# A change to a kernel

A Trainium2 kernel in Tile. Each change is traced through the code before it is run; then its result is given, and at the end why.

## The inputs

From the reference program:

~~~python
D_MODEL = 1024
BATCH = 1
SEQ = 256
DEPTH = 2
CHUNK = 64
Q_BLOCK = 128
ROPE_THETA = 10000.0
EPS = 1e-6
A_HEADS = 4
A_HEAD_DIM = 64
A_WIDTH = A_HEADS * 2 * A_HEAD_DIM
B_HEADS = 8
B_HEAD_DIM = 64
B_WIDTH = B_HEADS * B_HEAD_DIM
IDX_HEADS = 4
IDX_DIM = 64
TOPK_MAX = 256
C_HEADS = 8
C_HEAD_DIM = 64
C_WIDTH = C_HEADS * C_HEAD_DIM
C_LEFT_CHUNKS = 8
REL_CLIP = 256
N_EXPERTS = 16
N_GROUPS = 4
EXPERTS_PER_GROUP = N_EXPERTS // N_GROUPS
TOP_K = 2
D_FF_EXPERT = 512
N_BRANCHES = 3
IN_SIZES = (
    A_WIDTH, A_WIDTH, A_WIDTH,
    B_WIDTH, B_HEAD_DIM, B_HEAD_DIM,
    IDX_HEADS * IDX_DIM, IDX_DIM, IDX_HEADS,
    C_WIDTH, C_WIDTH, C_WIDTH,
    N_BRANCHES * D_MODEL,
)
IN_COLS = sum(IN_SIZES)
kernel_name = "hybrid_gated_diff_dsa_chunkband_grouped_moe"
~~~

The reference program's inputs, by name, type and shape:

~~~text
x: float32 [1, 256, 1024]
c: float32 [1, 1024]
positions: int32 [1, 256]
norm1_g: float32 [2, 1024]
norm2_g: float32 [2, 1024]
w_mod: float32 [2, 1024, 6144]
b_mod: float32 [2, 6144]
w_in: float32 [2, 1024, 7108]
lambda_q1: float32 [2, 64]
lambda_k1: float32 [2, 64]
lambda_q2: float32 [2, 64]
lambda_k2: float32 [2, 64]
a_norm_g: float32 [2, 128]
c_rel_bias: float32 [2, 8, 513]
w_branch_a: float32 [2, 512, 1024]
w_branch_b: float32 [2, 512, 1024]
w_branch_c: float32 [2, 512, 1024]
w_out: float32 [2, 1024, 1024]
router_w: float32 [1024, 16]
router_b: float32 [16]
exp_w1: float32 [2, 16, 1024, 512]
exp_w3: float32 [2, 16, 1024, 512]
exp_w2: float32 [2, 16, 512, 1024]
final_g: float32 [1024]
~~~

## The kernel

This version passes the check below. Parts that the changes do not touch are left out, as marked.

~~~python
import math
from contextlib import ExitStack
import numpy as np
import concourse.bass as bass
import concourse.tile as tile
from concourse import mybir
from concourse.masks import make_identity
F32 = mybir.dt.float32
F32R = mybir.dt.float32r
BF16 = mybir.dt.bfloat16
I32 = mybir.dt.int32
AF = mybir.ActivationFunctionType
# ... lines 13 to 16 left out
L = 2
D = 1024
T = 256
KT = D // 128
# ... lines 21 to 43 left out
HEAVY = list(range(3, 8))
HEAVY_W = [-(-(2 * T // (i + 1)) // 8) * 8 for i in HEAVY]
HEAVY_OFF = [sum(HEAVY_W[:j]) for j in range(len(HEAVY))]
HEAVY_GROUPS = [[0, 1], [2, 3, 4]]
LIGHT_OFF = sum(HEAVY_W)
# ... lines 49 to 61 stand in the diff
        self.nc = tc.nc
# ... lines 63 to 69 stand in the diff
        self.n_names = 0
    def nm(self, s):
        self.n_names += 1
        return f"{s}{self.n_names}"
    def psum(self, tag):
        return self.ps.tile([128, 512], F32, tag=tag, name=self.nm(tag), bufs={"mm": 3, "t": 2, "y": 3}[tag])
    def t(self, pool, shape, dt, tag, bufs=1):
        return pool.tile(shape, dt, tag=tag, name=self.nm(tag), bufs=bufs)
    def add(self, key, src, n=512, block=None, split=True):
        u = Unit(key, src, n, block)
        self.stream.append(u)
# ... lines 81 to 93 stand in the diff
        for u in self.stream:
            if u.key == key:
                assert u.tile is not None, key
# ... lines 97 to 103 stand in the diff
        if i >= len(self.preps):
            return False
        u = self.preps[i]
        if u.tile is None:
            return False
        nc = self.nc
        if u.halves is None:
            u.halves = []
        src = u.tile[:, 2 * h:2 * h + 2, :u.n]
        hi = self.t(self.ring, [128, 2, 512], F32R, "hi", HALF_BUFS)
        lo = self.t(self.ring, [128, 2, 512], F32R, "lo", HALF_BUFS)
        nc.scalar.copy(hi[:, :, :u.n], src)
        nc.vector.tensor_sub(lo[:, :, :u.n], src, hi[:, :, :u.n].bitcast(F32))
        u.halves.append((hi, lo))
        self.prep_at += 1
        if h == 1:
            self.release(u)
        return True
    def split_to(self, u, h, ahead=2):
        want = 2 * self.preps.index(u) + h
        while self.prep_at <= want:
            assert self.prep_one(), u.key
        while self.prep_at <= want + ahead:
            if not self.prep_one():
                break
        return u.halves[h]
    def prologue(self):
        nc, g, a = self.nc, self.g, self.a
        t = self.t
        self.sm = t(g, [128, SM_W], F32, "sm")
        nc.sync.dma_start(self.sm, a["smalls"])
        S = {k: self.sm[:, o:e] for k, (o, e) in SM.items()}
# ... lines 136 to 148 stand in the diff
            nc.vector.memset(self.ones, 1.0)
            self.ones_bf = t(g, [128, 128], BF16, "onesbf")
            nc.vector.memset(self.ones_bf, 1.0)
            self.tri = t(g, [128, 128], BF16, "tri")
            nc.vector.memset(self.tri, 1.0)
            nc.gpsimd.affine_select(self.tri, self.tri, pattern=[[1, 128]], compare_op=ALU.is_gt,
                                    fill=0.0, base=0, channel_multiplier=-1)
            self.slot = t(g, [128, 128], F32, "slot")
            nc.gpsimd.iota(self.slot, pattern=[[1, 128]], base=-1024, channel_multiplier=0,
# ... lines 158 to 169 left out
            nc.vector.tensor_add(self.sel, self.ident[:, 0:16], self.ident[:, 32:48])
            nc.vector.tensor_add(self.sel, self.sel, self.ident[:, 64:80])
            nc.vector.tensor_add(self.sel, self.sel, self.ident[:, 96:112])
            cs = t(pro, [128, 8], F32, "cs")
            nc.scalar.activation(cs, S["c"], AF.Silu)
# ... lines 175 to 213 left out
        self.mod = [t(g, [128, 6, 8], F32, f"mod{l}") for l in range(L)]
        self.scale = [[t(g, [128, 8], F32, f"sc{l}{j}") for j in range(2)] for l in range(L)]
    def mod_matmul(self, l, c):
        nc = self.nc
        acc = self.psum("mm")
        for h in range(2):
            u = self.raw(("mod", l, c, h))
            for q in range(4):
                nc.tensor.matmul(acc[32 * q:32 * q + 32], self.cact[:, 4 * h + q, :], u.tile[:, q, :],
                                 start=(h == 0), stop=(h == 1), tile_position=(0, 32 * q), skip_group_check=True)
            self.release(u)
        sb = self.t(self.g, [128, 512], F32, "modsb", 1)
        nc.scalar.copy(sb, acc)
        return sb
    def mod_finish(self, l, c, sb):
        nc = self.nc
        tp = self.psum("t")
        for b in range(4):
            nc.tensor.transpose(tp[:, 128 * b:128 * b + 128], sb[:, 128 * b:128 * b + 128], self.ident)
        j, k0 = divmod(4 * c, 8)
        out = self.mod[l][:, j, k0:k0 + 4]
        nc.vector.tensor_reduce(out, tp.rearrange("p (b q r) -> p b q r", b=4, q=4)[:, :, :, 0], axis=AX.X, op=ALU.add)
        o = SM["bmod"][0] + 48 * l + 4 * c
        nc.vector.tensor_add(out, out, self.sm[:, o:o + 4])
        if j in (1, 4):
            o = SM["n1" if j == 1 else "n2"][0] + 8 * l + k0
            nc.vector.scalar_tensor_tensor(self.scale[l][j // 4][:, k0:k0 + 4], out, 1.0, self.sm[:, o:o + 4],
                                           op0=ALU.add, op1=ALU.mult)
    def mod_chunk(self, l, c):
        self.mod_finish(l, c, self.mod_matmul(l, c))
    def sum_squares(self, acc, k):
        nc = self.nc
        sq = self.t(self.g, [128, T], F32, "uv", 2)
        nc.scalar.activation(sq, self.xT[:, k], AF.Square)
        nc.tensor.matmul(acc[:, :T], self.ones, sq, start=(k == 0), stop=(k == KT - 1))
    def rstd(self, acc):
        nc = self.nc
        std = self.t(self.g, [128, T], F32, "std")
        nc.scalar.activation(std, acc[:, :T], AF.Sqrt, bias=self.eps, scale=1.0 / D)
        nc.vector.reciprocal(std, std)
# ... lines 254 to 261 stand in the diff
            sh = shift[:, k:k + 1]
            if keep is None:
                nc.scalar.activation(self.uh[:, k], v, AF.Identity, bias=sh)
                nc.vector.scalar_tensor_tensor(self.ul[:, k], v, sh, self.uh[:, k].bitcast(F32),
# ... lines 266 to 271 stand in the diff
            u = self.raw((*key, h))
            for q in range(2):
                hi, lo = self.split_to(u, q)
                for tt in range(2):
                    o = outs[tt][:, :u.n]
                    for k in range(2):
                        kk = 4 * h + 2 * q + k
                        uh = self.uh[:, kk, 128 * tt:128 * tt + 128]
                        ul = self.ul[:, kk, 128 * tt:128 * tt + 128]
                        nc.tensor.matmul(o, uh, hi[:, k, :u.n], start=(kk == 0), stop=False)
                        nc.tensor.matmul(o, uh, lo[:, k, :u.n], start=False, stop=False)
                        nc.tensor.matmul(o, ul, hi[:, k, :u.n], start=False, stop=(kk == 7))
            yield
    def by_channel(self, key, outs, mh, ml):
        nc = self.nc
        for h in range(2):
            u = self.raw((*key, h))
            for q in range(2):
                hi, lo = self.split_to(u, q)
                for b in range(4):
                    o = outs[b // 2][:, T * (b % 2):T * (b % 2) + T]
                    cs = slice(128 * b, 128 * b + 128)
# ... lines 294 to 315 left out
    def to_channels(self, r, dst, tt):
        nc = self.nc
        tp = self.psum("t")
# ... lines 319 to 323 left out
        for tt in range(2):
# ... lines 325 to 333 left out
        for tt in range(2):
# ... lines 335 to 343 left out
    def scores(self, qt, q, blocks, k, kblock):
# ... lines 345 to 347 left out
        for j, b in enumerate(blocks):
            for r in range(2):
                rows = slice(64 * r, 64 * r + 64)
# ... lines 351 to 373 left out
    def top(self, qt, rounds):
# ... lines 375 to 377 left out
        for _ in range(rounds):
# ... lines 379 to 385 left out
    def softmax(self, br, qt, blocks, s):
# ... lines 387 to 393 left out
        for r in range(2):
            sv = s[r].rearrange("p (j k) -> p j k", j=nj)
            pv = p[:, r].rearrange("p (j k) -> p j k", j=nj)
            if br == "A":
# ... lines 398 to 400 left out
                src, scale = sv, 0.125
            else:
# ... lines 403 to 409 left out
                src, scale = pv, 1.0
# ... lines 411 to 425 left out
    def turn(self, br, p):
        nc = self.nc
        pT = self.t(self.w, [128, 2, 512], F32, "pT")
        for r in range(1 if br == "A" else 2):
            tp = self.psum("t")
# ... lines 431 to 434 left out
    def values(self, br, qt, blocks, pT):
# ... lines 436 to 440 left out
        for j, b in enumerate(blocks):
            js = slice(128 * j, 128 * j + 128)
# ... lines 443 to 474 left out
    def turn_a(self):
# ... lines 476 to 478 left out
        for qt in range(2):
            tp = self.psum("t")
            for b in range(4):
                nc.tensor.transpose(tp[:, 128 * b:128 * b + 128], self.oA[qt][:, 128 * b:128 * b + 128], self.ident)
            tv = tp.rearrange("p (b q) -> p b q", b=4)
# ... lines 484 to 487 left out
    def branch(self, br, c, first, last):
# ... lines 489 to 491 left out
        halves = [self.split_to(u, 0, 3), self.split_to(u, 1)]
# ... lines 493 to 511 left out
    def mixers(self, l):
# ... lines 513 to 517 left out
        after = {}
# ... lines 519 to 522 left out
        held = {}
# ... lines 524 to 527 left out
        def post(c):
            outs = held[c]
# ... lines 530 to 570 left out
        def job(name, br, qt, blocks, s0):
# ... lines 572 to 577 left out
            at(s0 + 3, lambda: self.values(br, qt, blocks, state.pop(name)))
# ... lines 579 to 586 left out
        at(12, lambda: setattr(self, "oA", [t(w, [128, 512], F32, "rope", 2) for _ in range(2)]))
# ... lines 588 to 594 left out
        mods = self.mod_plan[l]
        step = 0
        for i, c in enumerate(order):
            held[c] = [self.psum("mm") for _ in range(2)]
            gen = (self.by_token if c in ("bi", "bq", "aq", "ak", "av", "cv") else
                   lambda key, outs: self.by_channel(key, outs, self.uh, self.ul))(("in", l, c), held[c])
            for _ in gen:
                last = step == step_of[c] + 1
                if last:
# ... lines 604 to 611 stand in the diff
        def drain():
            for s in sorted(done):
                for fn in after[s]:
                    fn()
        if done:
# ... lines 617 to 619 left out
        self.acc = "B"
# ... lines 621 to 624 left out
        for c in ("gC0", "gC1"):
            outs = [self.psum("mm") for _ in range(2)]
            for _ in self.by_channel(("in", l, c), outs, self.uh, self.ul):
                pass
            if c == "gC0":
                self.sg["C"] = t(w, [128, KT, T], F32, "sg", 2)
            for d in range(2):
                k = 4 * int(c[2]) + 2 * d
                nc.scalar.activation(self.sg["C"][:, k:k + 2], outs[d].rearrange("p (e t) -> p e t", e=2), AF.Sigmoid)
        self.mh = t(self.g, [128, KT, T], F32R, "uh")
        self.ml = t(self.g, [128, KT, T], F32R, "ul")
        self.branch("C", 0, False, True)
        self.branch("C", 1, False, True)
        acc = self.psum("y")
        for oc in range(2):
            outs = [self.psum("mm") for _ in range(2)]
            for _ in self.by_channel(("out", l, oc), outs, self.mh, self.ml):
                pass
            for b in range(4):
                k = 4 * oc + b
                nc.vector.scalar_tensor_tensor(self.xT[:, k], outs[b // 2][:, T * (b % 2):T * (b % 2) + T],
# ... lines 646 to 652 stand in the diff
        rw = S["rw"].rearrange("p (k e) -> p k e", k=KT)
        lt = self.psum("mm")
        for k in range(KT):
            q = k % 4
            nc.tensor.matmul(lt[32 * q:32 * q + 32, :T], rw[:, k], rows[:, k], start=(k < 4), stop=(k >= 4),
                             tile_position=(0, 32 * q), skip_group_check=True)
        lts = t(e, [128, T], F32, "lts")
        nc.scalar.copy(lts, lt[:, :T])
# ... lines 661 to 666 stand in the diff
        nc.vector.tensor_add(sel, aff, S["rb"].unsqueeze(1).to_broadcast([128, 2, 16]))
        s4 = sel.rearrange("p a (g i) -> p (a g) i", i=4)
# ... lines 669 to 672 left out
        grp = t(e, [128, 8], F32, "grp")
        nc.vector.tensor_reduce(grp, pair, axis=AX.X, op=ALU.max)
        gv = grp.rearrange("p (a g) -> p a g", a=2)
# ... lines 676 to 679 left out
        nc.vector.tensor_tensor(rank, rank, self.down16[:, 0:4].unsqueeze(1).to_broadcast([128, 2, 4]), op=ALU.mult)
        nc.vector.tensor_reduce(best, rank, axis=AX.X, op=ALU.max)
        nc.vector.tensor_tensor(rank, rank, best.unsqueeze(2).to_broadcast([128, 2, 4]), op=ALU.not_equal)
        nc.vector.tensor_scalar(rank, rank, NEG, None, op0=ALU.mult)
        nc.vector.tensor_tensor(s4, s4, rank.rearrange("p a g -> p (a g)").unsqueeze(2).to_broadcast([128, 8, 4]),
                                op=ALU.add)
        m8 = t(e, [128, 2, 8], F32, "em8")
        mask = t(e, [128, 2, 16], F32, "mask")
        for tt in range(2):
            nc.vector.max(m8[:, tt], sel[:, tt])
        nc.vector.memset(m8[:, :, 2:8], -NEG)
# ... lines 691 to 696 stand in the diff
        for tt in range(2):
            nc.tensor.matmul(cnt[:, :16], self.ones_bf, maskb[:, tt], start=(tt == 0), stop=(tt == 1))
        key = t(e, [128, 16], F32, "key")
        nc.vector.scalar_tensor_tensor(key, cnt[:, :16], 32.0, self.down16, op0=ALU.mult, op1=ALU.add)
        big = t(e, [128, 16, 16], F32, "big")
        nc.vector.tensor_tensor(big, key.unsqueeze(1).to_broadcast([128, 16, 16]),
                                key.unsqueeze(2).to_broadcast([128, 16, 16]), op=ALU.is_gt)
        place = t(e, [128, 16], F32, "place")
        nc.vector.tensor_reduce(place, big, axis=AX.X, op=ALU.add)
        at = t(e, [128, 16, 16], F32, "at")
        nc.vector.tensor_tensor(at, place.unsqueeze(1).to_broadcast([128, 16, 16]),
                                self.up16.unsqueeze(2).to_broadcast([128, 16, 16]), op=ALU.is_equal)
        nc.vector.tensor_tensor(big, at, self.up16.unsqueeze(1).to_broadcast([128, 16, 16]), op=ALU.mult)
        who = t(e, [128, 16], F32, "who")
        nc.vector.tensor_reduce(who, big, axis=AX.X, op=ALU.add)
        self.who = t(e, [128, 16], I32, "whoi")
        nc.vector.tensor_copy(self.who, who)
# ... lines 714 to 719 stand in the diff
        nc.vector.tensor_reduce(wsum, comb, axis=AX.X, op=ALU.add)
        nc.vector.reciprocal(wsum, wsum)
        nc.vector.tensor_tensor(comb, comb, wsum.unsqueeze(2).to_broadcast([128, 2, 16]), op=ALU.mult)
        self.combp = t(e, [128, 2, 16], F32, "combp")
        maskp = t(e, [128, 2, 16], F32, "maskp")
        for src, dst in ((mask, maskp), (comb, self.combp)):
            for tt in range(2):
                nc.vector.tensor_tensor(big, at, src[:, tt].unsqueeze(1).to_broadcast([128, 16, 16]), op=ALU.mult)
                nc.vector.tensor_reduce(dst[:, tt], big, axis=AX.X, op=ALU.add)
        nc.vector.tensor_copy(maskb, maskp)
        rk = self.psum("mm")
# ... lines 731 to 734 left out
        nc.vector.scalar_tensor_tensor(rank2, maskp, -1024.0, rk[:, :32].rearrange("p (a e) -> p a e", a=2),
                                       op0=ALU.mult, op1=ALU.add)
        self.comb2 = t(e, [128, 2, 32], F32R, "comb2")
        nc.scalar.copy(self.comb2[:, :, 0:16], self.combp)
        nc.vector.tensor_sub(self.comb2[:, :, 16:32], self.combp, self.comb2[:, :, 0:16].bitcast(F32))
        self.oh = t(e, [128, 2, SLOTS], F32R, "oh")
        for tt in range(2):
            nc.vector.tensor_tensor(self.oh[:, tt, LIGHT_OFF:].rearrange("p (i s) -> p i s", s=64),
                                    self.slot[:, 0:64].unsqueeze(1).to_broadcast([128, NE - LIGHT0, 64]),
                                    rank2[:, tt, LIGHT0:].unsqueeze(2).to_broadcast([128, NE - LIGHT0, 64]),
                                    op=ALU.is_equal)
            for j, i in enumerate(HEAVY):
# ... lines 747 to 752 stand in the diff
        return self.regs[i]
    def to_tokens(self, rows):
        nc = self.nc
        self.th = self.t(self.e, [128, 2, D], F32R, "th")
        self.tl = self.t(self.e, [128, 2, D], F32R, "tl")
        for tt in range(2):
            for c in range(2):
                tp = self.psum("t")
                for b in range(4):
                    nc.tensor.transpose(tp[:, 128 * b:128 * b + 128], rows[:, 4 * c + b, 128 * tt:128 * tt + 128],
                                        self.ident)
                cs = slice(512 * c, 512 * c + 512)
                nc.scalar.copy(self.th[:, tt, cs], tp)
                nc.vector.tensor_sub(self.tl[:, tt, cs], tp, self.th[:, tt, cs].bitcast(F32))
    def gather_heavy(self, grp):
        nc = self.nc
        js = HEAVY_GROUPS[grp]
        o = HEAVY_OFF[js[0]]
        w = sum(HEAVY_W[j] for j in js)
        gh = self.t(self.e, [128, KT, 232], F32R, "gh")
        gl = self.t(self.e, [128, KT, 232], F32R, "gl")
        for k in range(0, KT, 2):
            for part, (src, dst) in enumerate(((self.th, gh), (self.tl, gl))):
                ps = self.psum("y")
# ... lines 777 to 783 left out
    def gather_light(self, grp):
        nc = self.nc
        o = LIGHT_OFF + 256 * grp
        self.gb = self.t(self.e, [128, KT, T], F32, "rows")
        for k in range(0, KT, 2):
            ps = self.psum("y")
            for b in range(2):
                n = 0
                for src in (self.th, self.tl):
                    for tt in range(2):
                        nc.tensor.matmul(ps[:, T * b:T * b + T], src[:, tt, 128 * (k + b):128 * (k + b) + 128],
                                         self.oh[:, tt, o:o + T], start=(n == 0), stop=(n == 3))
                        n += 1
            (nc.scalar.copy if k % 4 == 0 else nc.vector.tensor_copy)(self.gb[:, k:k + 2],
                                                                       ps.rearrange("p (b s) -> p b s", b=2))
    def back(self, o, w):
        nc = self.nc
        tp = self.psum("t")
        for tt in range(2):
            nc.tensor.transpose(tp[0:w, 128 * tt:128 * tt + 128], self.oh[:, tt, o:o + w].bitcast(F32), self.ident)
        for tt in range(2):
            nc.tensor.matmul(tp[0:w, T:T + 32], self.oh[:, tt, o:o + w], self.comb2[:, tt], start=(tt == 0),
                             stop=(tt == 1), skip_group_check=True)
        st = self.t(self.e, [128, T], F32R, "st", 3)
        nc.vector.tensor_copy(st[0:w], tp[0:w, 0:T])
        cw2 = self.t(self.e, [128, 32], F32, "cw2", 3)
        nc.vector.tensor_copy(cw2[0:w], tp[0:w, T:T + 32])
# ... lines 811 to 835 stand in the diff
                    hi, lo = self.split_to(u, q)
                    for tt in range(2):
                        for k in range(2):
                            kk = 4 * h + 2 * q + k
                            uh = self.uh[:, kk, 128 * tt:128 * tt + 128]
                            ul = self.ul[:, kk, 128 * tt:128 * tt + 128]
# ... lines 842 to 870 stand in the diff
                    oo = o[:, T * e:T * e + T]
                    cs = slice(128 * (2 * d + e), 128 * (2 * d + e) + 128)
                    for b in range(4):
                        hi, lo = halves[b // 2]
                        nc.tensor.matmul(oo, hi[:, b % 2, cs], gh[:, b], start=(b == 0), stop=False)
                        nc.tensor.matmul(oo, hi[:, b % 2, cs], gl[:, b], start=False, stop=False)
                        nc.tensor.matmul(oo, lo[:, b % 2, cs], gh[:, b], start=False, stop=(b == 3))
                self.residual(l, 4 * c + 2 * d, o)
            yield
    def heavy_in(self, l, j):
        nc = self.nc
# ... lines 882 to 889 stand in the diff
                u = self.raw(("ex", l, i, wn, h))
                for q in range(2):
                    hi, lo = self.split_to(u, q)
                    for k in range(2):
                        kk = 4 * h + 2 * q + k
# ... lines 895 to 903 stand in the diff
            o = self.psum("y")
            for e in range(2):
                cs = slice(512 * c + 128 * (2 * d + e), 512 * c + 128 * (2 * d + e) + 128)
                nc.tensor.matmul(o[:, T * e:T * e + T], yh[0:w, cs], st[0:w], start=True, stop=False)
                nc.tensor.matmul(o[:, T * e:T * e + T], yl[0:w, cs], st[0:w], start=False, stop=True)
            self.residual(l, 4 * c + 2 * d, o)
    def keep_y(self, o, c, w, yh, yl):
        cs = slice(512 * c, 512 * c + 512)
        self.nc.scalar.copy(yh[0:w, cs], o[0:w])
        self.nc.vector.tensor_sub(yl[0:w, cs], o[0:w], yh[0:w, cs].bitcast(F32))
# ... lines 914 to 920 stand in the diff
        yield
        yh = self.t(self.e, [128, D], F32R, "yeh")
# ... lines 923 to 929 stand in the diff
                    f = 2 * q + b
                    nc.tensor.matmul(o[0:w], gh[:, f, 0:w], hi[:, b], start=(f == 0), stop=False)
                    nc.tensor.matmul(o[0:w], gh[:, f, 0:w], lo[:, b], start=False, stop=False)
                    nc.tensor.matmul(o[0:w], gl[:, f, 0:w], hi[:, b], start=False, stop=(f == 3))
            self.keep_y(o, c, w, yh, yl)
            yield
        for c in range(2):
            self.scatter(l, c, w, st, yh, yl)
            yield
    def light_in(self, l, p):
# ... lines 940 to 947 stand in the diff
                us = [self.raw(("ex", l, i + x, wn, h)) for x in range(2)]
                for k in range(4):
                    kk = 4 * h + k
                    for x in range(2):
                        nc.tensor.matmul(o[64 * x:64 * x + 64], self.gb[:, kk, s0 + 64 * x:s0 + 64 * x + 64],
# ... lines 953 to 966 stand in the diff
        yh = self.t(self.e, [128, D], F32R, "yeh")
# ... lines 968 to 974 stand in the diff
                                     start=(b == 0), stop=(b == 3), skip_group_check=True)
            for u in us:
                self.release(u)
            self.keep_y(o, c, 128, yh, yl)
            yield
        for c in range(2):
            self.scatter(l, c, 128, st, yh, yl)
# ... lines 982 to 1008 stand in the diff
            return lambda: w[r0:r0 + 512, c0:c0 + n].rearrange("(k p) n -> p k n", p=128)
        def mod(l, c):
            for h in range(2):
                self.add(("mod", l, c, h), block(a["w_mod"][l], 512 * h, 512 * c), split=False)
        def proj(l, c):
            c0, n = COLS[c]
            for h in range(2):
                self.add(("in", l, c, h), block(a["w_in"][l], 512 * h, c0, n), n)
        self.mod_plan = [{3: 4, 5: 5, 7: 6, 9: 7, 11: 8, 13: 9, 15: 10, 17: 11}, {3: 6, 5: 7, 7: 8, 9: 9}]
        order = ["bi", "bq", "aq", "ak", "av", "gB0", "cq", "ck", "cv", "gB1", "gA0", "gA1"]
        for l in range(L):
            if l == 0:
                for c in range(4):
                    mod(0, c)
            for i, c in enumerate(order):
                c0, n = COLS[c]
                for h in range(2):
                    self.add(("in", l, c, h), block(a["w_in"][l], 512 * h, c0, n), n)
                    s = 2 * i + h
                    if s in self.mod_plan[l]:
                        mod(l, self.mod_plan[l][s])
            for br in ("b", "a"):
                for c in range(2):
                    self.add(("br", l, br.upper(), c), block(a["w_branch_" + br][l], 0, 512 * c))
            proj(l, "gC0")
            proj(l, "gC1")
            for c in range(2):
                self.add(("br", l, "C", c), block(a["w_branch_c"][l], 0, 512 * c))
            for oc in range(2):
                for h in range(2):
                    self.add(("out", l, oc, h), block(a["w_out"][l], 512 * h, 512 * oc))
            for c in (range(0, 6) if l == 0 else range(10, 12)):
                mod(1, c)
            def expert(i, wn, h, split, l=l):
                def src():
                    r = self.reg(i)
                    if wn == "w2":
                        v = a["exp_w2"][l][bass.ds(r, 1), :, 512 * h:512 * h + 512]
                    else:
# ... lines 1048 to 1060 stand in the diff
        self.prologue()
# ... lines 1062 to 1096 stand in the diff
    f = {k: np.asarray(v) for k, v in inputs.items()}
    def cols(v):
        return v.reshape(-1, 128).T
    inv = (10000.0 ** (-np.arange(32) / 32)).astype(np.float32)
    rw = np.zeros((128, KT, 32), np.float32)
    rw[:, :, :NE] = f["router_w"].reshape(KT, 128, NE).transpose(1, 0, 2)
# ... lines 1103 to 1132 left out
~~~

## The check

Each version is built for the chip and then run in the instruction-level simulator with its race detector on. The run must end, and the outputs must be finite and agree with the reference within bounds. A version can fail by a data race, a semaphore race, a deadlock, NaN or inf, wrong values, a read of memory that it has not written, or a refusal by the build. The simulator fills memory that was never written with NaN and refuses most reads of bytes that still belong to an earlier tile. Tile gives a tile its slot at its first write; tiles of one tag take their slots in the order in which the code first writes them, while other ready work may be reordered; a deadlock over slots is found when the kernel is built.

## Change 1, to the kernel above

~~~diff
--- before.py
+++ after.py
@@ -49,13 +49,28 @@
 LIGHT0 = 8
 SLOTS = LIGHT_OFF + 64 * (NE - LIGHT0)
 SEQ = ["D0", "L0", "D1", "L1", "D2", "H0", "H1", "L2", "H2", "H3", "H4", "L3"]
-RAW_BUFS = 5
-HALF_BUFS = 5
+RAW_BUFS = 6
+RAW_EXTRA = 1
+HALF_BUFS = 4
+def expert_steps():
+    steps, prev = [], None
+    for name in SEQ + [None]:
+        outs = []
+        if prev is not None:
+            outs = [("out", prev, x) for x in range(3 if prev[0] == "D" else 5)]
+        if name is not None:
+            for x in range(4):
+                steps.append(("in", name, x))
+                steps += outs[x:x + 1] if x < 3 else outs[3:]
+        else:
+            steps += outs
+        prev = name
+    return steps
 class Unit:
-    __slots__ = ("src", "n", "key", "tile", "read", "halves", "block")
+    __slots__ = ("src", "n", "key", "tile", "slot", "halves", "block")
     def __init__(self, key, src, n=512, block=None):
         self.key, self.src, self.n, self.block = key, src, n, block
-        self.tile, self.read, self.halves = None, False, None
+        self.tile, self.slot, self.halves = None, None, None
 class Kernel:
     def __init__(self, ctx, tc, a):
         self.ctx, self.tc, self.a = ctx, tc, a
@@ -63,7 +78,9 @@
         self.g = ctx.enter_context(tc.tile_pool(name="g", bufs=1))
         self.ring = ctx.enter_context(tc.tile_pool(name="ring", bufs=1))
         self.ps = ctx.enter_context(tc.tile_pool(name="ps", bufs=1, space=PSUM))
-        self.stream, self.issued, self.done = [], 0, 0
+        self.stream, self.issued = [], 0
+        self.slots = [f"raw{i}" for i in range(RAW_BUFS)]
+        self.e = None
         self.preps = []
         self.prep_at = 0
         self.ready = set()
@@ -81,13 +98,16 @@
         if split:
             self.preps.append(u)
     def pump(self):
-        while self.done < len(self.stream) and self.stream[self.done].read:
-            self.done += 1
-        while self.issued < len(self.stream) and self.issued < self.done + RAW_BUFS:
+        while self.issued < len(self.stream):
             u = self.stream[self.issued]
             if u.block is not None and u.block not in self.ready:
                 return
-            u.tile = self.t(self.ring, [128, 4, 512], F32, "raw", RAW_BUFS)
+            fits = [x for x in self.slots if x[0] == "r" or u.block is not None]
+            if not fits:
+                return
+            u.slot = fits[0]
+            self.slots.remove(u.slot)
+            u.tile = self.t(self.ring if u.slot[0] == "r" else self.e, [128, 4, 512], F32, u.slot)
             self.nc.sync.dma_start(u.tile[:, :, :u.n], u.src())
             self.issued += 1
     def raw(self, key):
@@ -97,7 +117,8 @@
                 return u
         raise KeyError(key)
     def release(self, u):
-        u.read = True
+        if u.slot[0] == "r" or self.e is not None:
+            self.slots.append(u.slot)
         self.pump()
     def prep_one(self):
         i, h = divmod(self.prep_at, 2)
@@ -136,13 +157,13 @@
         self.S = S
         posi = t(g, [128, 2], I32, "posi")
         nc.sync.dma_start(posi, a["positions"])
+        self.xT = t(g, [128, KT, T], F32, "xT")
+        nc.sync.dma_start(self.xT, a["x"].rearrange("(k p) t -> p k t", p=128))
         self.pump()
-        self.xT = t(g, [128, KT, T], F32, "xT")
         tmp = self.tc.tile_pool(name="pro", bufs=1)
         with tmp as pro:
             lamq = t(pro, [128, 2, 256], F32, "lamq")
             nc.sync.dma_start(lamq, a["lams"].rearrange("p (a b) -> p a b", a=2))
-            nc.sync.dma_start(self.xT, a["x"].rearrange("(k p) t -> p k t", p=128))
             self.ident = t(g, [128, 128], F32, "ident")
             make_identity(nc, self.ident)
             self.ones = t(g, [128, 128], F32, "ones")
@@ -254,8 +275,9 @@
         return std
     def modulate(self, rstd, scale, shift, keep=None):
         nc = self.nc
-        self.uh = self.t(self.g, [128, KT, T], F32R, "uh")
-        self.ul = self.t(self.g, [128, KT, T], F32R, "ul")
+        if keep is None:
+            self.uh = self.t(self.g, [128, KT, T], F32R, "uh")
+            self.ul = self.t(self.g, [128, KT, T], F32R, "ul")
         for k in range(KT):
             v = self.t(self.g, [128, T], F32, "uv", 2)
             nc.vector.scalar_tensor_tensor(v, self.xT[:, k], scale[:, k:k + 1], rstd, op0=ALU.mult, op1=ALU.mult)
@@ -266,6 +288,8 @@
                                                op0=ALU.add, op1=ALU.subtract)
             else:
                 nc.scalar.activation(keep[:, k], v, AF.Identity, bias=sh)
+            if k % 2:
+                yield
     def by_token(self, key, outs):
         nc = self.nc
         for h in range(2):
@@ -604,8 +628,10 @@
                     post(c)
                 for fn in after.get(step, ()):
                     fn()
+                if step - 1 in mods:
+                    self.mod_finish(l, mods[step - 1], held.pop("mod"))
                 if step in mods:
-                    self.mod_chunk(l, mods[step])
+                    held["mod"] = self.mod_matmul(l, mods[step])
                 step += 1
         n = step
         done = [s for s in after if s >= n]
@@ -646,7 +672,7 @@
                                                self.mod[l][:, 2, k:k + 1], self.xT[:, k], op0=ALU.mult, op1=ALU.add)
                 self.sum_squares(acc, k)
         return acc
-    def route(self, l, rows):
+    def route(self, l, rows, fill):
         nc, e = self.nc, self.e
         t = self.t
         S = self.S
@@ -661,6 +687,12 @@
         lg = self.psum("mm")
         for tt in range(2):
             nc.tensor.matmul(lg[:, 16 * tt:16 * tt + 16], lts[:, 128 * tt:128 * tt + 128], self.sel, start=True, stop=True)
+        late = []
+        def more(n=1):
+            for _ in range(n):
+                if fill:
+                    lc = fill.pop(0)
+                    late.append((lc, self.mod_matmul(*lc)))
         aff = t(e, [128, 2, 16], F32, "aff")
         nc.scalar.activation(aff, lg[:, :32].rearrange("p (a e) -> p a e", a=2), AF.Sigmoid)
         sel = t(e, [128, 2, 16], F32, "rsel")
@@ -691,6 +723,7 @@
         for tt in range(2):
             nc.vector.match_replace(sel[:, tt], m8[:, tt], sel[:, tt], PICKED)
         nc.vector.tensor_scalar(mask, sel, 0.5 * (NEG + PICKED), None, op0=ALU.is_lt)
+        more()
         maskb = t(e, [128, 2, 16], BF16, "maskb")
         nc.vector.tensor_copy(maskb, mask)
         cnt = self.psum("mm")
@@ -714,6 +747,10 @@
         self.regs = {}
         self.ready.add(l)
         self.pump()
+        self.to_tokens(rows)
+        for lc, sb in late:
+            self.mod_finish(*lc, sb)
+        late = []
         comb = t(e, [128, 2, 16], F32, "comb")
         wsum = t(e, [128, 2], F32, "wsum")
         nc.vector.tensor_mul(comb, aff, mask)
@@ -747,6 +784,15 @@
                 o, wd = HEAVY_OFF[j], HEAVY_W[j]
                 nc.vector.tensor_scalar(self.oh[:, tt, o:o + wd], self.slot[:, :wd], rank2[:, tt, i:i + 1], None,
                                         op0=ALU.is_equal)
+        while fill:
+            more()
+            lc, sb = late.pop(0)
+            self.mod_finish(*lc, sb)
+        self.uh = t(self.g, [128, KT, T], F32R, "uh")
+        self.ul = t(self.g, [128, KT, T], F32R, "ul")
+        for k in range(KT):
+            nc.scalar.copy(self.uh[:, k], rows[:, k])
+            nc.vector.tensor_sub(self.ul[:, k], rows[:, k], self.uh[:, k].bitcast(F32))
     def reg(self, i):
         if i not in self.regs:
             self.regs[i] = self.nc.values_load(self.who[0:1, i:i + 1], engines=(SP,), min_val=0, max_val=NE - 1)
@@ -811,25 +857,34 @@
         cw = self.t(self.e, [128, 16], F32, "cw", 3)
         nc.vector.tensor_add(cw[0:w], cw2[0:w, 0:16], cw2[0:w, 16:32])
         return st, cw
-    def gated(self, p1, p3, weights):
-        nc = self.nc
-        top = max(r.stop for r, _ in weights)
+    def silu(self, p1, w):
         sil = self.t(self.e, [128, FF], F32, "sil", 2)
+        self.nc.scalar.activation(sil[0:w], p1[0:w], AF.Silu)
+        return sil
+    def gated(self, sil, p3, weights):
         g = self.t(self.e, [128, FF], F32, "gg", 2)
-        nc.scalar.activation(sil[0:top], p1[0:top], AF.Silu)
         for r, col in weights:
-            nc.vector.scalar_tensor_tensor(g[r], sil[r], col, p3[r], op0=ALU.mult, op1=ALU.mult)
+            self.nc.vector.scalar_tensor_tensor(g[r], sil[r], col, p3[r], op0=ALU.mult, op1=ALU.mult)
         return g
     def residual(self, l, k, ps):
         nc = self.nc
         for b in range(2):
             nc.vector.scalar_tensor_tensor(self.xT[:, k + b], ps[:, T * b:T * b + T], self.mod[l][:, 5, k + b:k + b + 1],
                                            self.xT[:, k + b], op0=ALU.mult, op1=ALU.add)
+    def turn_g(self, g, w, dst_h, dst_l, off):
+        nc = self.nc
+        tp = self.psum("t")
+        for b in range(4):
+            nc.tensor.transpose(tp[:, w * b:w * b + w], g[0:w, 128 * b:128 * b + 128], self.ident[0:w, 0:w])
+        tv = tp[:, :4 * w].rearrange("p (b s) -> p b s", b=4)
+        nc.scalar.copy(dst_h[:, :, off:off + w], tv)
+        if dst_l is not None:
+            nc.vector.tensor_sub(dst_l[:, :, off:off + w], tv, dst_h[:, :, off:off + w].bitcast(F32))
     def dense_in(self, l, i):
         nc = self.nc
-        outs = []
+        sils = []
         for wn in ("w1", "w3"):
-            o = [self.psum("mm"), self.psum("mm")] if wn == "w1" else [self.psum("mm"), self.psum("y")]
+            o = [self.psum("mm"), self.psum("mm")]
             for h in range(2):
                 u = self.raw(("ex", l, i, wn, h))
                 for q in range(2):
@@ -842,29 +897,24 @@
                             nc.tensor.matmul(o[tt], uh, hi[:, k], start=(kk == 0), stop=False)
                             nc.tensor.matmul(o[tt], uh, lo[:, k], start=False, stop=False)
                             nc.tensor.matmul(o[tt], ul, hi[:, k], start=False, stop=(kk == 7))
+                if h == 1:
+                    if wn == "w1":
+                        sils = [self.silu(o[tt], 128) for tt in range(2)]
+                    else:
+                        self.g_out = [self.gated(sils[tt], o[tt], [(slice(0, 128), self.combp[:, tt, i:i + 1])])
+                                      for tt in range(2)]
                 yield
-            outs.append(o)
-        self.g_tiles = [self.gated(outs[0][tt], outs[1][tt], [(slice(0, 128), self.combp[:, tt, i:i + 1])])
-                        for tt in range(2)]
-    def turn_g(self, g, w, dst_h, dst_l, off):
-        nc = self.nc
-        tp = self.psum("t")
-        for b in range(4):
-            nc.tensor.transpose(tp[:, w * b:w * b + w], g[0:w, 128 * b:128 * b + 128], self.ident[0:w, 0:w])
-        tv = tp[:, :4 * w].rearrange("p (b s) -> p b s", b=4)
-        nc.scalar.copy(dst_h[:, :, off:off + w], tv)
-        if dst_l is not None:
-            nc.vector.tensor_sub(dst_l[:, :, off:off + w], tv, dst_h[:, :, off:off + w].bitcast(F32))
     def dense_out(self, l, i):
         nc = self.nc
+        gs = self.g_out
         gh = self.t(self.e, [128, 4, T], F32R, "gth")
         gl = self.t(self.e, [128, 4, T], F32R, "gtl")
         for tt in range(2):
-            self.turn_g(self.g_tiles[tt], 128, gh, gl, 128 * tt)
+            self.turn_g(gs[tt], 128, gh, gl, 128 * tt)
         yield
         for c in range(2):
             u = self.raw(("ex", l, i, "w2", c))
-            halves = [self.split_to(u, 0, 3), self.split_to(u, 1)]
+            halves = [self.split_to(u, 0, 2), self.split_to(u, 1)]
             for d in range(2):
                 o = self.psum("y")
                 for e in range(2):
@@ -882,8 +932,8 @@
         i, w = HEAVY[j], HEAVY_W[j]
         gh, gl, base = self.gx
         s = slice(HEAVY_OFF[j] - base, HEAVY_OFF[j] - base + w)
-        self.hback = self.back(HEAVY_OFF[j], w)
-        outs = []
+        st, cw = self.back(HEAVY_OFF[j], w)
+        sil = None
         for wn in ("w1", "w3"):
             o = self.psum("mm")
             for h in range(2):
@@ -895,9 +945,12 @@
                         nc.tensor.matmul(o[0:w], gh[:, kk, s], hi[:, k], start=(kk == 0), stop=False)
                         nc.tensor.matmul(o[0:w], gh[:, kk, s], lo[:, k], start=False, stop=False)
                         nc.tensor.matmul(o[0:w], gl[:, kk, s], hi[:, k], start=False, stop=(kk == 7))
+                if h == 1:
+                    if wn == "w1":
+                        sil = self.silu(o, w)
+                    else:
+                        self.g_out = (self.gated(sil, o, [(slice(0, w), cw[0:w, i:i + 1])]), st)
                 yield
-            outs.append(o)
-        self.hg = self.gated(outs[0], outs[1], [(slice(0, w), self.hback[1][0:w, i:i + 1])])
     def scatter(self, l, c, w, st, yh, yl):
         nc = self.nc
         for d in range(2):
@@ -914,7 +967,7 @@
     def heavy_out(self, l, j):
         nc = self.nc
         i, w = HEAVY[j], HEAVY_W[j]
-        g, st = self.hg, self.hback[0]
+        g, st = self.g_out
         gh = self.t(self.e, [128, 4, T], F32R, "gth")
         gl = self.t(self.e, [128, 4, T], F32R, "gtl")
         self.turn_g(g, w, gh, gl, 0)
@@ -923,7 +976,7 @@
         yl = self.t(self.e, [128, D], F32R, "yel")
         for c in range(2):
             u = self.raw(("ex", l, i, "w2", c))
-            o = self.psum("mm")
+            o = self.psum("y")
             for q in range(2):
                 hi, lo = self.split_to(u, q)
                 for b in range(2):
@@ -940,8 +993,8 @@
         nc = self.nc
         i = LIGHT0 + 2 * p
         s0 = 128 * (p % 2)
-        self.lback = self.back(LIGHT_OFF + 128 * p, 128)
-        outs = []
+        st, cw = self.back(LIGHT_OFF + 128 * p, 128)
+        sil = None
         for wn in ("w1", "w3"):
             o = self.psum("mm")
             for h in range(2):
@@ -953,14 +1006,17 @@
                                          us[x].tile[:, k], start=(kk == 0), stop=(kk == 7), skip_group_check=True)
                 for u in us:
                     self.release(u)
+                if h == 1:
+                    if wn == "w1":
+                        sil = self.silu(o, 128)
+                    else:
+                        self.g_out = (self.gated(sil, o, [(slice(0, 64), cw[0:64, i:i + 1]),
+                                                          (slice(64, 128), cw[64:128, i + 1:i + 2])]), st)
                 yield
-            outs.append(o)
-        cw = self.lback[1]
-        self.lg = self.gated(outs[0], outs[1], [(slice(0, 64), cw[0:64, i:i + 1]), (slice(64, 128), cw[64:128, i + 1:i + 2])])
     def light_out(self, l, p):
         nc = self.nc
         i = LIGHT0 + 2 * p
-        g, st = self.lg, self.lback[0]
+        g, st = self.g_out
         gt = self.t(self.e, [128, 4, 128], F32, "gt")
         self.turn_g(g, 128, gt, None, 0)
         yield
@@ -968,7 +1024,7 @@
         yl = self.t(self.e, [128, D], F32R, "yel")
         for c in range(2):
             us = [self.raw(("ex", l, i + x, "w2", c)) for x in range(2)]
-            o = self.psum("mm")
+            o = self.psum("y")
             for b in range(4):
                 for x in range(2):
                     nc.tensor.matmul(o[64 * x:64 * x + 64], gt[:, b, 64 * x:64 * x + 64], us[x].tile[:, b],
@@ -982,27 +1038,23 @@
             yield
     def experts(self, l):
         gathered = set()
-        def need(kind, grp):
-            if (kind, grp) not in gathered:
-                gathered.add((kind, grp))
-                (self.gather_heavy if kind == "H" else self.gather_light)(grp)
-        prev = None
-        def run(gen):
-            if gen is not None:
-                for _ in gen:
-                    pass
-        for name in SEQ:
+        gens = {}
+        ins = {"D": self.dense_in, "H": self.heavy_in, "L": self.light_in}
+        outs = {"D": self.dense_out, "H": self.heavy_out, "L": self.light_out}
+        for what, name, x in expert_steps():
             kind, n = name[0], int(name[1:])
-            if kind == "H":
-                need("H", next(x for x, js in enumerate(HEAVY_GROUPS) if n in js))
-                inn, out = self.heavy_in(l, n), lambda n=n: self.heavy_out(l, n)
-            elif kind == "L":
-                need("L", n // 2)
-                inn, out = self.light_in(l, n), lambda n=n: self.light_out(l, n)
-            else:
-                inn, out = self.dense_in(l, n), lambda n=n: self.dense_out(l, n)
-            run(inn)
-            run(out())
+            if what == "in" and x == 0:
+                grp = None
+                if kind == "H":
+                    grp = next(y for y, js in enumerate(HEAVY_GROUPS) if n in js)
+                elif kind == "L":
+                    grp = n // 2
+                if grp is not None and (kind, grp) not in gathered:
+                    gathered.add((kind, grp))
+                    (self.gather_heavy if kind == "H" else self.gather_light)(grp)
+            if x == 0:
+                gens[what, name] = (ins if what == "in" else outs)[kind](l, n)
+            next(gens[what, name], None)
     def plan(self):
         a = self.a
         def block(w, r0, c0, n=512):
@@ -1048,13 +1100,17 @@
                         v = a["exp_" + wn][l][bass.ds(r, 1), 512 * h:512 * h + 512, :]
                     return v.rearrange("o (k p) n -> p (o k) n", p=128)
                 self.add(("ex", l, i, wn, h), src, block=l, split=split)
-            for name in SEQ:
+            for what, name, x in expert_steps():
                 kind, n = name[0], int(name[1:])
                 ids = {"D": [n], "H": [HEAVY[n % len(HEAVY)]], "L": [LIGHT0 + 2 * n, LIGHT0 + 2 * n + 1]}[kind]
-                for wn in ("w1", "w3", "w2"):
-                    for h in range(2):
-                        for i in ids:
-                            expert(i, wn, h, kind != "L")
+                for i in ids:
+                    if what == "in":
+                        expert(i, ("w1", "w3")[x // 2], x % 2, kind != "L")
+                    elif x in (1, 2):
+                        expert(i, "w2", x - 1, kind != "L")
+    def warm(self, n):
+        for _ in range(n):
+            self.prep_one()
     def build(self):
         nc, tc = self.nc, self.tc
         self.plan()
@@ -1062,35 +1118,34 @@
         acc = self.psum("y")
         for k in range(KT):
             self.sum_squares(acc, k)
+        rstd = self.rstd(acc)
         for c in range(4):
             self.mod_chunk(0, c)
         for l in range(L):
             m = self.mod[l]
-            self.modulate(self.rstd(acc), self.scale[l][0], m[:, 0])
+            for _ in self.modulate(rstd, self.scale[l][0], m[:, 0]):
+                self.warm(1)
             with tc.tile_pool(name=f"w{l}", bufs=1) as self.w:
                 acc = self.mixers(l)
             with tc.tile_pool(name=f"e{l}", bufs=1) as self.e:
+                self.slots += [f"x{i}" for i in range(RAW_EXTRA)]
                 rows = self.t(self.e, [128, KT, T], F32, "rows")
-                self.modulate(self.rstd(acc), self.scale[l][1], m[:, 3], rows)
-                fill = [(1, c) for c in (range(0, 6) if l == 0 else range(10, 12))]
-                for lc in fill[:2]:
-                    self.mod_chunk(*lc)
-                self.route(l, rows)
-                for lc in fill[2:]:
-                    self.mod_chunk(*lc)
-                for k in range(KT):
-                    nc.scalar.copy(self.uh[:, k], rows[:, k])
-                    nc.vector.tensor_sub(self.ul[:, k], rows[:, k], self.uh[:, k].bitcast(F32))
-                self.to_tokens(rows)
+                for _ in self.modulate(self.rstd(acc), self.scale[l][1], m[:, 3], rows):
+                    pass
+                self.route(l, rows, [(1, c) for c in (range(0, 6) if l == 0 else range(10, 12))])
                 self.experts(l)
+                self.slots = [x for x in self.slots if x[0] == "r"]
+            self.e = None
             acc = self.psum("y")
             for k in range(KT):
                 self.sum_squares(acc, k)
-        rstd = self.rstd(acc)
+            rstd = self.rstd(acc)
         fg = self.S["fg"]
+        out = self.a["out"].rearrange("(k p) t -> p k t", p=128)
         for k in range(KT):
             nc.vector.scalar_tensor_tensor(self.xT[:, k], self.xT[:, k], fg[:, k:k + 1], rstd, op0=ALU.mult, op1=ALU.mult)
-        nc.sync.dma_start(self.a["out"].rearrange("(k p) t -> p k t", p=128), self.xT)
+            if k % 4 == 3:
+                nc.sync.dma_start(out[:, k - 3:k + 1], self.xT[:, k - 3:k + 1])
 def kernel(**inputs):
     import concourse.bacc as bacc
     from concourse.bass_utils import run_bass_kernel_spmd
~~~

### Trace

1. The hunks in order.
- Constants: `RAW_BUFS` 5 to 6, `RAW_EXTRA = 1`, `HALF_BUFS` 5 to 4; `expert_steps()` interleaves one expert's out steps with the next one's in steps.
- `pump`/`release`: one tag per slot (`raw0`..`raw5` in `ring`, `x0` in `self.e`), handed out from a free list.
- `prologue`: the `xT` DMA moves ahead of `pump`.
- `modulate`: becomes a generator; `uh`/`ul` allocated only when `keep is None`.
- `mixers`: `mod_finish` delayed one step; touches `modsb`.
- `route`: takes `fill`, calls `to_tokens`, writes new `uh`/`ul`.
- `silu`/`gated` split; `dense_in` uses four `mm` tiles; `g_out` replaces three attributes; heavy and light w2 outputs move to `y`; lookahead 3 to 2 in `dense_out`.
- `experts`, `plan`: both follow `expert_steps()`.
- `build`: `warm`, `rstd` moved, output DMA in two halves.

2. Step order. For prev P and next N: in0, out0, in1, out1, in2, out2, in3, then `outs[3:]`. `dense_out` yields 3 times (turn, c=0, c=1); heavy and light yield 5 times. The in generators yield 4 times, and `silu`/`gated` now sit before the yield, so nothing is lost by never exhausting them. out0 reads `self.g_out` before N's in3 overwrites it. `plan` adds w2 at out1 and out2, the steps that call `raw(... "w2", c)`, so stream order equals use order.

3. Does lookahead overrun four half buffers? `split_to(u, h, ahead)` prepares through `want + ahead`. With `ahead=2`, halves want..want+2 are live: three. In `dense_out`, `split_to(u, 0, 2)` reaches 2i+2, `split_to(u, 1)` reaches 2i+3; halves 2i..2i+3 are four tiles, and 2i is read afterwards. That fits exactly.

4. `branch` is outside the diff: `halves = [self.split_to(u, 0, 3), self.split_to(u, 1)]`. The first call prepares through 2i+3; the second has want 2i+1, also through 2i+3. Four tiles, and the writer of 2i+3 needs the slot of 2i-1, whose readers were all issued earlier. The old `dense_out` line with 3 gave the same bound, so both forms fit `HALF_BUFS = 4`. The rest of `branch` is left out.

5. `warm(1)` runs at k = 1, 3, 5, 7: at most four `prep_one` calls. At l=0 `prep_at` is 0, so halves 0..3 are written, if loaded. `by_token` then asks h0 q0: want 0, through 2, nothing new. q1: through 3, nothing new. h1 q0: want 2, through 4; half 0's matmuls are already issued. At l=1 the last split unit is H4's w2 (i=7). The stream after H4 w2 c1 holds L3 w3 h1 (two units), L3 w2 (four units), then `("in",1,"bi",0)`. At H4 out2 the six raw slots plus `x0` matter: issued and unread are w3 h1 ×2 and w2 ×4, plus H4's own unit until it is released.

6. Can the lookahead reach `bi` early, so that warm adds four to halves already pending? H4 w2 c1 is itself released inside lookahead: at out1, `split_to(c0, q=1)` has want 2i+1 and prepares through 2i+3, which is c1's h=1, so `release` fires there. At that point L3 w3 h0 ×2 (in2) precede c1 in the stream and are unread. After in2 releases them, the unread units are w3 h1 ×2 and w2 ×4: six, with seven slots in all. One slot is free, so `bi` h0 is issued if a free slot is an `r` slot, since its `block` is None.

7. Which slot is free? `fits[0]` takes the oldest fitting slot; `x0` is never skipped by expert units. In steady state the list is empty and each release goes to the next stream unit. Number the tail: s0 H4w2c0, s1,s2 L3w3h0, s3 H4w2c1, s4,s5 w3h1, s6..s9 w2, s10 bi0, s11 bi1. Outstanding units are seven. After s0..s3 are released, outstanding are s4..s10, provided the slot offered to s10 is an `r` slot. Releases in order: s0 and s3 (lookahead, during in1/out1 or earlier), then s1, s2. The last release, of s2, funds s10. So `bi` h0 is loaded before out2 unless s2 sat in `x0`.

8. Then out2 runs `split_to(c1, 0)`: want 2i+2, through 2i+4, which is bi0's half 0. `split_to(c1, 1)`: through 2i+5, bi0's half 1, which releases s10's slot; `pump` issues s11 with it. So two `bi` halves are pending at the end of the layer. If s2 held `x0`, s10 is unissued, `prep_one` returns False and nothing is pending; with seven rotating slots that is the less likely case, and the full rotation is too long to run here.

9. Layer 1's `modulate`: `warm(1)` four times. Call 1 (k=1) writes bi1 half 0, call 2 (k=3) bi1 half 1: four `hi`/`lo` tiles live, none read yet. Call 3 (k=5) prepares `("in",1,"bq",0)` half 0; by then L3's releases have let `pump` issue it. This fifth `hi` tile needs the slot of bi0's half 0, freed only after `by_token`'s matmuls on it. Those at kk=0,1 read `uh[:, 0]`, `uh[:, 1]`, `ul[:, 0]`, `ul[:, 1]`, written before k=5, for both tt. Call 4 needs half 1's slot: kk=2,3, also written earlier.

10. Is that a cycle? The readers need `uh`/`ul` slices 0..3, the `mm` tiles of `held["bi"]`, and halves already written. None depends on the fifth or sixth tile. Tile assigns a slot at first write, so the `nc.scalar.copy` into the fifth `hi` waits for those matmuls, and they do not need `uh[:, 6]`, `uh[:, 7]`. The overrun delays; it does not block.

11. PSUM. `dense_in`: w1 takes two `mm`, freed by `silu` at in1; w3's second tile waits only on that. `sil` and `gg` have 2 bufs: `gg` tiles of P are read at out0, before N's in3 writes. `st` (3 bufs): P's and N's live, two. `gather_light(1)` rewrites tag `rows` at L2 in0, after `to_tokens` and the `uh` copies in `route`; L1's in steps finished earlier.

12. `modsb` has one buf. In `mixers`, plan steps are odd, so finish at step+1 ≤ 18 precedes the next matmul, within 24 steps. In `route`, one `more()` then finish, then pairs. `self.raw(("mod",1,c,h))` is satisfied: these are unblocked units refilled on each release.

13. `x0` across pools: `self.slots` is filtered after `experts`, all expert units are released by then, and only blocked units use it. SBUF: `ring` gains 8 KiB raw, loses 2×4 KiB halves; `e` gains 8 KiB. The total cannot be formed.

14. `rstd` for l=0 is held through `mod_chunk`, which does not touch `std`. The output DMA at k=3 reads slices 0..3, written by the loop before it.

15. Weighing: no certain fault. The riskiest access is the fifth `hi` tile in layer 1's `warm`, closed by `kk = 4 * h + 2 * q + k`, which ties its predecessor's readers to early slices only. A slot deadlock remains the main residual risk, then space for `x0`. A pass is expected.

Verdict before the run: it passes the check (chance of passing: 66 in 100).

### Result

The version passed the check.

## Why change 1 passed

A near version deadlocked:

~~~text
DeadlockException: Deadlock detected!
Tile uh491_2829 (needed by I-2868, InstTensorCopy from kernel.py::534) is waiting for a slot of tag 'uh' of pool 'g' (bufs=1); all of that tag's slots are held by uh71_279.
Tile raw2504_2907 (needed by I-2908, InstDMACopy from kernel.py::111) is waiting for a slot of tag 'raw2' of pool 'ring' (bufs=1); all of that tag's slots are held by raw2463_2532.
If the tiles on a line above must be live at the same time, raise bufs= for their tag or give some of them another tag.
  line 1180, in kernel: with tile.TileContext(nc) as tc, ExitStack() as ctx:
~~~

From that version to this one:

~~~diff
--- before.py
+++ after.py
@@ -789,4 +789,6 @@
             lc, sb = late.pop(0)
             self.mod_finish(*lc, sb)
+        self.uh = t(self.g, [128, KT, T], F32R, "uh")
+        self.ul = t(self.g, [128, KT, T], F32R, "ul")
         for k in range(KT):
             nc.scalar.copy(self.uh[:, k], rows[:, k])
~~~

The break point is the last statement group of `route`, which copies `rows` into `uh`/`ul`. The change made `modulate` allocate those tiles only `if keep is None`, so the call with `rows` no longer makes new ones. Meanwhile `mixers` has taken the same one-buffer tags again: `self.mh = t(self.g, [128, KT, T], F32R, "uh")`.

Without `self.uh = t(self.g, [128, KT, T], F32R, "uh")` and its `ul` twin in `route`, `nc.scalar.copy(self.uh[:, k], rows[:, k])` writes into the tile from the first `modulate`. That tile then stays live through `dense_in`. A tile's slot is freed only after all its accessors, and `mh` needs that slot at its first write. The late copy reads `rows`, which follows from `xT`, which follows from `by_channel(("out", l, oc), outs, self.mh, self.ml)`. That is a cycle, set by the code and the stated slot rule.

The message fits: `uh491_2829` waits for tag 'uh', `bufs=1`, held by `uh71_279`; the waiting copy at line 534 is line 510 before the change, inside the left-out lines of `branch`, which `mixers` calls right after allocating `mh`; this fits `mh` waiting on the first `uh`. The 'raw2' line is likely a consequence of the stalled consumers. The kernel before the change was protected by the unconditional allocation in `modulate`. With the two lines, the tag's tiles `uh`, `mh`, new `uh` have lifetimes in sequence. The near version gave no program; the chip is not run.

The trace in hindsight. The trace missed the decisive check: step 1 lists "new `uh`/`ul`" in `route`, step 11 only mentions the copies, and no step tests the shared tag with `mh`. Step 15 named the fifth `hi` tile instead.

Step 7's order of releases holds: s0 and s3 are released by the end of out1, and s1 and s2 follow at in2. Step 1 undercounts: `g_out` replaces five attributes, `g_tiles`, `hg`, `hback`, `lg` and `lback`. Step 5's "if loaded" and step 8's slot for s2 were left as guesses; step 4 rested partly on left-out lines of `branch`.

The pass settles both open doubts for the build: no slot deadlock in `warm`, and room for `x0`.

To carry over. When an allocation of a one-buffer tag is made conditional or moved, list every tile of that tag in code order and check that each later write through the old name goes to a freshly allocated tile. A late write to the old tile holds the slot that the tile in between needs.
